# A change to a kernel

A Trainium2 kernel in raw Bass for eight cores. Each change is traced through the code before it is run; then its result is given, and at the end why.

## The inputs

From the reference program:

~~~python
D_MODEL = 1024
BATCH = 8
SEQ = 4096
DEPTH = 1
MEM_LEN = 256
MIX_WIDTH = D_MODEL
A_WIDTH = MIX_WIDTH // 2
B_WIDTH = MIX_WIDTH - A_WIDTH
A_HEADS = 4
A_HEAD_DIM = A_WIDTH // A_HEADS
B_HEADS = 4
CHUNK = 128
CONV_W = 3
IN_A = 2 * A_WIDTH
IN_B = 3 * B_WIDTH
IN_TOTAL = IN_A + IN_B
X_HEADS = 4
X_HEAD_DIM = D_MODEL // X_HEADS
D_FF = ((8 * D_MODEL // 3 + 255) // 256) * 256
EPS = 1e-6
kernel_name = "hybrid_sgu_shortconv_xattn_layer"
def setup_inputs(seed: int = 0) -> dict:
    key = jax.random.key(seed)
    ks = jax.random.split(key, 24)
    f32 = jnp.float32
    nrm = lambda k, shape, scale: jax.random.normal(k, shape, f32) * scale
    gain = lambda k, n: 1.0 + 0.02 * jax.random.normal(k, (n,), f32)
    return {
        "x": jax.random.normal(ks[0], (BATCH, SEQ, D_MODEL), f32),
        "mem": jax.random.normal(ks[1], (BATCH, MEM_LEN, D_MODEL), f32),
        "ln_mix_g": gain(ks[2], D_MODEL),
        "w_in": nrm(ks[3], (D_MODEL, IN_TOTAL), D_MODEL ** -0.5),
        "sgu_ln_g": gain(ks[4], A_WIDTH),
        "sgu_ln_b": nrm(ks[5], (A_WIDTH,), 0.02),
        "w_spatial": nrm(ks[6], (A_HEADS, CHUNK, CHUNK), CHUNK ** -0.5),
        "b_spatial": 1.0 + nrm(ks[7], (A_HEADS, CHUNK), 0.02),
        "conv_w": nrm(ks[8], (CONV_W, B_WIDTH), CONV_W ** -0.5),
        "grp_norm_a": gain(ks[9], A_WIDTH),
        "grp_norm_b": gain(ks[10], B_WIDTH),
        "w_out": nrm(ks[11], (MIX_WIDTH, D_MODEL), MIX_WIDTH ** -0.5),
        "ln_attn_g": gain(ks[12], D_MODEL),
        "ln_mem_g": gain(ks[13], D_MODEL),
        "w_q": nrm(ks[14], (D_MODEL, D_MODEL), D_MODEL ** -0.5),
        "w_kv": nrm(ks[15], (D_MODEL, 2 * D_MODEL), D_MODEL ** -0.5),
        "w_o": nrm(ks[16], (D_MODEL, D_MODEL), D_MODEL ** -0.5),
        "ln_ffn_g": gain(ks[17], D_MODEL),
        "w_gate_up": nrm(ks[18], (D_MODEL, 2 * D_FF), D_MODEL ** -0.5),
        "w_down": nrm(ks[19], (D_FF, D_MODEL), D_FF ** -0.5),
        "ln_final_g": gain(ks[20], D_MODEL),
    }
~~~

## The kernel

This version passes the check below. Parts that the changes do not touch are left out, as marked.

~~~python
import numpy as np
import concourse.bass as bass
import concourse.mybir as mybir
from concourse.bass_utils import run_bass_kernel_spmd
from itertools import count
F32 = mybir.dt.float32
BF16 = mybir.dt.bfloat16
U8 = mybir.dt.uint8
AF = mybir.ActivationFunctionType
ALU = mybir.AluOpType
AX = mybir.AxisListType
D = 1024
SEQ = 4096
T = 512
NS = SEQ // T
MEM = 256
DFF = 2816
KF = DFF // 128
EPS = 1e-6
SLOT = 8192
C_MIX, C_ATT, C_FFN, C_FIN, C_MEM = 0, 8, 16, 24, 32
# ... lines 22 to 27 left out
    def wait_ge(self, sem, n):
        if n > self.seen.get(sem.name, 0):
            self.seen[sem.name] = n
            self.e.wait_ge(sem, n)
def build_program():
    nc = bass.Bass("TRN2", target_bir_lowering=False)
    x_d = nc.dram_tensor("x", [128, NS, 8, T], F32, kind="ExternalInput").ap()
# ... lines 35 to 42 left out
    w_gu_d = nc.dram_tensor("w_gate_up", [11, 128, 2, 8, 256], F32, kind="ExternalInput").ap()
    w_dn_d = nc.dram_tensor("w_down", [8, 128, KF, 128], F32, kind="ExternalInput").ap()
# ... lines 45 to 47 left out
    y_d = nc.dram_tensor("y", [128, NS, 8, T], F32, kind="ExternalOutput").ap()
# ... lines 49 to 75 left out
    o_h = alloc(KF * 1024)
# ... lines 77 to 81 left out
    big = nc.alloc_sbuf_tensor("big", [128, total], U8)
# ... lines 83 to 113 left out
    xs = view(o_x, F32, 3, 8, 512)
    xnA = view(o_xa, BF16, 8, 512)
    xnB = view(o_xb, BF16, 8, 512)
    hb = view(o_h, BF16, KF, 512)
# ... lines 118 to 155 left out
    def bank(b):
        return ps[:, b * 512:(b + 1) * 512]
# ... lines 158 to 162 left out
    (pe_v, pe_u, pe_gc, pe_val, pe_gb, pe_sp, pe_wout, pe_score, pe_tr, pe_vo, pe_gate, pe_up, pe_down, pe_sum,
     pe_E, pe_kv, pe_qk, pe_vof) = sems(
        "pe_v pe_u pe_gc pe_val pe_gb pe_sp pe_wout pe_score pe_tr pe_vo pe_gate pe_up pe_down pe_sum "
# ... lines 166 to 169 left out
        "act_kv act_qk act_vof act_gx")
    (dve_sq0, dve_sx, dve_sf, dve_so, dve_sa, dve_sb, dve_bn, dve_mv, dve_nm, dve_zp, dve_z, dve_t1,
     dve_t2, dve_gb, dve_sm, dve_ga, dve_rw, dve_gx, dve_mx, dve_nb, dve_rc, dve_pn, dve_rv, dve_mul, dve_rd,
     dve_padd, dve_qadd, dve_wt, dve_idb, dve_E, dve_mem, dve_vof) = sems(
        "dve_sq0 dve_sx dve_sf dve_so dve_sa dve_sb dve_bn dve_mv dve_nm dve_zp dve_z dve_t1 "
        "dve_t2 dve_gb dve_sm dve_ga dve_rw dve_gx dve_mx dve_nb dve_rc dve_pn dve_rv dve_mul dve_rd "
        "dve_padd dve_qadd dve_wt dve_idb dve_E dve_mem dve_vof")
    (pool_ones, pool_id0, pool_id, pool_zc, pool_wt) = sems("pool_ones pool_id0 pool_id pool_zc pool_wt")
    (in_cvec, in_wsp, in_bsp, in_mem, in_wv) = sems("in_cvec in_wsp in_bsp in_mem in_wv")
    in_xq = [sems("in_x0a in_x0b in_x0c in_x0d"), sems("in_x1a in_x1b in_x1c in_x1d")]
    in_x = sems("in_xb0 in_xb1 in_xb2")
    out_y = sems("out_y0 out_y1 out_y2")
    out_yl = sems("out_yl0 out_yl1 out_yl2 out_yl3")
    in_r1 = sems("in_r1a in_r1b in_r1c")
    in_r2 = sems("in_r2a in_r2b in_r2c")
# ... lines 185 to 200 stand in the diff
        return view(o_r2 + (g % 3) * SLOT, BF16, *shape)
    P_AT = {("a", 1): 0, ("b", 1): 1, ("a", 2): 2, ("a", 3): 3, ("b", 2): 4, ("b", 3): 5}
    for c_ in range(1, 8):
        P_AT["t", c_] = 5 + c_
        P_AT["f", c_] = 12 + c_
    P_FIRST = {"b": 1, "a": 2, "t": 3, "f": 4}
    def q_at(cls, i):
        if cls == "mem":
            return 0
        if cls == "x":
            return 7 + 14 * (i - 2)
        return 14 + 14 * i if i < NS - 2 else 14 * (NS - 2) + 7 + 7 * (i - NS + 2)
    def q_first(cls, i):
        if cls == "mem":
            return 1
        if cls == "x":
            return 2 * i - 2
        return 3 + 2 * i if i < NS - 2 else 2 * NS - 2 + (i - NS + 2)
# ... lines 219 to 231 left out
    def gu_bank(j, hf):
        if j in (9, 10):
            return 4 + 2 * (j - 9) + hf
        return (2 * j + hf - (4 if j > 10 else 0)) % 3
# ... lines 236 to 238 left out
    with nc.Block() as block:
        @block.tensor
        def _(e):
            pe = Waits(e)
            n_sum = [0]
            def product(out, ws, xk, done, first=None):
                nk = len(ws)
                for k in range(nk):
                    if first is not None:
                        first(k)
                    ins = e.matmul(out, lhsT=ws[k], rhs=xk[k], start=(k == 0), stop=(k == nk - 1))
                ins.then_inc(done, 1)
            def r1(n, k, *shape):
                g = g1(n, k)
                if k >= 8:
                    pe.wait_ge(in_fold[k - 8], 16 * (n - 1))
                else:
                    pe.wait_ge(in_r1[g % 3], 16 * cast1(g))
                return slot1(g, *shape)
            def ring2(g, *shape):
# ... lines 259 to 266 stand in the diff
            xa = [xnA[:, k, :] for k in range(8)]
            xb = [xnB[:, k, :] for k in range(8)]
            xh = [xa, xb]
            def v(n, j):
                w = r1(n, 0, 8, 512)
                pe.wait_ge(dve_sx, 40 + 8 * (n - 1))
                pe.wait_ge(dve_rv, 8 * n - 3 + j)
                if n == 2:
                    pe.wait_ge(dve_mul if j % 2 else act_silu, 10 + j // 2)
                product(bank(4 + j), [xnA[:, k, j * 128:(j + 1) * 128] for k in range(8)],
                        [w[:, k, :] for k in range(8)], pe_v)
            def u(n, m):
                w = r1(n, 1, 8, 512)
                pe.wait_ge(act_gv, 4 * n + m + 1)
                product(bank(4 + m), [w[:, k, m * 128:(m + 1) * 128] for k in range(8)], xa, pe_u)
            def gc(n, m):
# ... lines 283 to 291 left out
                product(bank((4, 5, 6, 5)[m]), [w[:, k, 0:128] for k in range(8)], xa, pe_gc)
            def val(n, m):
# ... lines 294 to 302 left out
                product(bank((5, 6, 7, 6)[m]), [w[:, k, 128:256] for k in range(8)], xa, pe_val)
            def gb(n, m):
# ... lines 305 to 313 left out
                product(bank((6, 7, 4, 7)[m]), [w[:, k, 256:384] for k in range(8)], xa, pe_gb)
# ... lines 315 to 342 left out
            def sum_f(i):
                pe.wait_ge(dve_padd, 20 * i + 20)
                pe.wait_ge(act_tr, 4 * i + 4)
                sum_of(ones, 1)
# ... lines 347 to 363 left out
            def wout(n, m):
# ... lines 365 to 375 left out
                product(bank(4 + m % 4), [w[:, k, mc:mc + 128] for k in range(8)], [ynb[:, k, :] for k in range(8)],
                        pe_wout, first)
            def score(n, t):
# ... lines 379 to 385 left out
                for k in range(8):
                    for hf in range(2):
                        ins = e.matmul(b2[:, hf * 512:(hf + 1) * 512], lhsT=xnA[:, k, t * 128:(t + 1) * 128],
                                       rhs=q[hf][:, k, :], start=(k == 0), stop=(k == 7))
                ins.then_inc(pe_score, 1)
# ... lines 391 to 396 left out
                for k in range(8):
                    ins = e.transpose(b[:, k * 128:(k + 1) * 128], pnb[:, t, k * 128:(k + 1) * 128], idb)
                ins.then_inc(pe_tr, 1)
            def vo(n, m):
                w = r1(n, 10 + m // 4, 8, 512)
                pe.wait_ge(act_tr, 4 * n + 4)
                if m < 4:
                    pe.wait_ge(act_exp, 4 * n + 4)
                else:
                    pe.wait_ge(dve_rv, 8 * n + m - 3)
                mc = (m % 4) * 128
                product(bank(4 + m % 4), [w[:, k, mc:mc + 128] for k in range(8)], [pTk[:, :, k, :] for k in range(8)],
                        pe_vo)
            def g(i, j):
# ... lines 411 to 417 stand in the diff
                        if i == 0:
                            pe.wait_ge(dve_rv, 16)
                        elif n < NS:
                            pe.wait_ge((dve_gb, act_gc, dve_z, dve_gb)[at - 18], 4 * n + (3 if at == 18 else 4))
                        else:
                            pe.wait_ge(dve_rv, 8 * n)
                    elif at < 3:
                        if i == 0:
                            pe.wait_ge(act_vof, 8)
                            pe.wait_ge(dve_vof, 8)
                        else:
                            pe.wait_ge(dve_rd, 8 * i - 2 + at)
# ... lines 430 to 436 stand in the diff
                def first(k):
                    pe.wait_ge(dve_mul, 22 * i + (22 if m or k == 21 else 21))
                product(bank(d_bank(m)), [w[:, k, :] for k in range(KF)], [hb[:, k, :] for k in range(KF)], pe_down,
                        first)
            def sum_x_head(b):
                bank3()
                pe.wait_ge(dve_E, 4 * b)
                for c in range(8):
                    pe.wait_ge(dve_sq0 if c % 2 else act_sq0, 4 * b + c // 2 + 1)
                    ins = e.matmul(bank(3), lhsT=ones, rhs=sq0[:, c, :], start=(c == 0), stop=(c == 7))
                ins.then_inc(pe_sum, 1)
            def sum_head(cls, b, n_add):
                pe.wait_ge(dve_padd, n_add)
                sum_of(ones, ACB_HEAD[cls, b])
            def hv(b, j):
# ... lines 452 to 466 left out
                product(out, [xn[b][:, k, j * 128:(j + 1) * 128] for k in range(8)], [w[:, k, :] for k in range(8)],
                        pe_v, first)
            def hu(b, m):
# ... lines 470 to 482 left out
                product(out, [w[:, k, m * 128:(m + 1) * 128] for k in range(8)], xh[b], pe_u)
            def hgc_(k):
# ... lines 485 to 493 left out
                product(bank(4 if k else 5), [w[:, q, 0:128] for q in range(8)], xh[b], pe_gc)
            def hval(k):
# ... lines 496 to 503 left out
                product(bank(5 if k else 6), [w[:, q, 128:256] for q in range(8)], xh[b], pe_val)
            def hgb(k):
# ... lines 506 to 513 left out
                product(bank(6 if k else 7), [w[:, q, 256:384] for q in range(8)], xh[b], pe_gb)
# ... lines 515 to 525 left out
            def hwout(b, m):
# ... lines 527 to 537 left out
                product(bank(4 + m % 4), [w[:, k, mc:mc + 128] for k in range(8)], hyn[b], pe_wout, first)
            def hscore(b, t):
# ... lines 540 to 546 left out
                for k in range(8):
                    for hf in range(2):
                        ins = e.matmul(b2[:, hf * 512:(hf + 1) * 512], lhsT=xn[b][:, k, t * 128:(t + 1) * 128],
                                       rhs=qkr[hf][:, k, :], start=(k == 0), stop=(k == 7))
                ins.then_inc(pe_score, 1)
# ... lines 552 to 560 left out
            def hvo(b, m):
# ... lines 562 to 570 left out
                product(bank(4 + m % 4), [vor[m // 4][:, k, mc:mc + 128] for k in range(8)],
                        [hpk[b][:, :, k, :] for k in range(8)], pe_vo)
            def kv(c):
# ... lines 574 to 582 left out
                product(bank(c % 8 % 3)[:, 0:MEM], [w[:, k, mc:mc + 128] for k in range(8)],
# ... lines 584 to 596 left out
            def vof(f):
# ... lines 598 to 605 left out
                product(bank(VOF_BANK[f % 5]), [KVT[:, h * 2 + kk, mc * 128:(mc + 1) * 128] for kk in range(2)],
# ... lines 607 to 701 left out
            pe.wait_ge(act_tr, 8)
            sum_head("f", 0, 33)
            for m in range(1, 8):
                hvo(1, m)
            for i in range(NS):
                n = i + 1
                if i == 0:
                    for j in range(8):
                        g(0, j)
                    sum_head("f", 1, 40)
                    g(0, 8)
                    sum_x(2)
                    for j in range(9, 22):
                        g(0, j)
                    for m in range(8):
# ... lines 717 to 725 stand in the diff
                    sum_o(i)
                    break
                for j in range(4):
                    v(n, j)
                u(n, 0)
                u(n, 1)
                sum_o(i - 1)
                u(n, 2)
                u(n, 3)
                g(i, 0)
                gc(n, 0)
                val(n, 0)
                g(i, 1)
                gb(n, 0)
                sp(n, 0)
# ... lines 741 to 768 left out
                for j in range(17, 22):
                    g(i, j)
                score(n, 0)
                sum_t(n)
                d(i, 0)
                score(n, 1)
                if n + 1 < NS:
                    sum_x(n + 1)
                d(i, 1)
                score(n, 2)
                tr(n, 0)
                d(i, 2)
                score(n, 3)
                tr(n, 1)
                d(i, 3)
# ... lines 784 to 794 stand in the diff
            act = Waits(e)
            n_sum = count(1)
            def rstd(s, N, lo=0, hi=512, dst=None):
                k = next(n_sum)
                act.wait_ge(pe_sum, k)
                out = std[:, s, lo:hi] if dst is None else dst
                e.activation(out=out, in_=bank(3)[:, lo:hi], func=AF.Ln, bias=EPS, scale=1.0 / N).then_inc(act_ln, 1)
                act.wait_ge(act_ln, k)
                e.activation(out=out, in_=out, func=AF.Exp, scale=-0.5).then_inc(act_rstd, 1)
            def rstd_first():
                act.wait_ge(pe_sum, next(n_sum))
                for p, (lo, hi) in enumerate(((0, 128), (128, 256), (256, 512))):
                    out = std[:, 0, lo:hi]
                    ins = e.activation(out=out, in_=bank(3)[:, lo:hi], func=AF.Ln, bias=EPS, scale=1.0 / D)
                    if p < 2:
# ... lines 810 to 822 left out
            def square(dst, src, done):
                e.activation(out=dst, in_=src, func=AF.Square).then_inc(done, 1)
# ... lines 825 to 876 left out
            def sqt(n, m):
                act.wait_ge(dve_rw, 8 * n + m + 1)
                p_square("t", n, m, xs[:, n % 3, m, :])
            def sqf(n, m):
                act.wait_ge(dve_rv, 8 * n + m + 1)
                p_square("f", n, m, xs[:, n % 3, m, :])
            def sqx(m, c):
                act.wait_ge(in_x[m % 3], in_xn(m))
                q_square("x", m, c, xs[:, m % 3, c, :])
            def sqo(i, m):
                act.wait_ge(dve_rd, 8 * i + m + 1)
                q_square("o", i, m, xs[:, i % 3, m, :])
            def silu(i, j):
                act.wait_ge(pe_gate, 22 * i + j + 1)
                act.wait_ge(dve_mul, 22 * i + j - 1)
                e.activation(out=sg[:, j % 2, :], in_=bank(gu_bank(j, 0)), func=AF.Silu).then_inc(act_silu, 1)
# ... lines 893 to 900 left out
            def trc(n, t):
                act.wait_ge(pe_tr, 4 * n + t + 1)
                act.wait_ge(pe_vo, 8 * n)
                e.copy(out=pTb[:, t, :], in_=bank(3).bitcast(BF16)).then_inc(act_tr, 1)
            def sqx_head(b, c):
                act.wait_ge(in_xq[b][c // 2], 16)
                act.wait_ge(pe_sum, b)
                square(sq0[:, c, :], xs[:, b, c, :], act_sq0)
# ... lines 909 to 948 left out
            def hsqt(b, m):
                act.wait_ge(dve_rw, 8 * b + m + 1)
                p_square_head("t", b, m, xs[:, b, m, :])
            def hgx(b, m):
                act.wait_ge(dve_rw, 8 * b + m + 1)
                e.activation(out=xn[b][:, m, :], in_=xs[:, b, m, :], func=AF.Copy,
                             scale=cvec[:, C_ATT + m:C_ATT + m + 1]).then_inc(act_gx, 1)
            def hsqf(b, m):
                act.wait_ge(dve_rv, 8 * b + m + 1)
                p_square_head("f", b, m, xs[:, b, m, :])
# ... lines 959 to 970 left out
            def kv(c):
# ... lines 972 to 974 left out
                e.mul(out=KVT[:, c % 8, :], in_=bank(c % 8 % 3)[:, 0:MEM],
                      mul=0.0625 if c < 8 else 1.0).then_inc(act_kv, 1)
# ... lines 977 to 980 left out
            def vof(f):
                act.wait_ge(pe_vof, f + 1)
                act.wait_ge(pe_score, 8)
# ... lines 984 to 1092 left out
                hsqf(1, m)
            for i in range(NS):
                n = i + 1
                if i == 0:
                    for j in range(8):
                        silu(0, j)
                        sqx(2, j)
                    act.wait_ge(dve_sf, 8)
                    rstd(1, D)
                    rstd(0, D)
                    silu(0, 8)
                    for j in range(9, 22):
                        silu(0, j)
                    for m in range(7):
                        sqo(0, m)
# ... lines 1108 to 1117 stand in the diff
                    act.wait_ge(dve_so, 8 * i)
                    rstd(2, D)
                    break
                gv(n, 0)
                sqo(i - 1, 7)
                for j in range(1, 4):
                    gv(n, j)
                for m in range(4):
                    gu(n, m)
                ln(n)
                act.wait_ge(dve_so, 8 * i - 8)
                rstd(2, D)
                for j in range(4):
                    vn(n, j)
                silu(i, 0)
                gc(n, 0)
                tap0(n, 0)
                silu(i, 1)
# ... lines 1136 to 1138 left out
                silu(i, 2)
                gc(n, 1)
                tap0(n, 1)
                silu(i, 3)
# ... lines 1143 to 1145 left out
                silu(i, 4)
                gc(n, 2)
                tap0(n, 2)
                silu(i, 5)
                gc(n, 3)
                sqb(n, 2)
                silu(i, 6)
                tap0(n, 3)
                silu(i, 7)
# ... lines 1155 to 1157 left out
                silu(i, 8)
                nx = n + 1 < NS
                silu(i, 9)
                silu(i, 10)
                sqt(n, 0)
                sqt(n, 1)
                for q in range(2, 8):
                    silu(i, 9 + q)
                    sqt(n, q)
                for j in range(17, 22):
                    silu(i, j)
                    if nx and j < 21:
                        sqx(n + 1, 2 * j - 34)
                        sqx(n + 1, 2 * j - 33)
                rstd(0, D, 0, 4, rst[:, n % 2, :])
                exps(n, 0)
                if nx:
                    rstd(0, D)
                sqo(i, 0)
                exps(n, 1)
                sqo(i, 1)
                exps(n, 2)
                trc(n, 0)
                sqo(i, 2)
                exps(n, 3)
                trc(n, 1)
                sqo(i, 3)
# ... lines 1185 to 1195 stand in the diff
            n_sum = count(1)
            def tt(out, a_, b_, op, done):
                e.tensor_tensor(out=out, in0=a_, in1=b_, op=op).then_inc(done, 1)
            def p_add(cls, n, c):
                k = 20 * n + P_AT[cls, c]
                dve.wait_ge(act_psq, k + 1)
                s = 0 if cls in "at" else 1
                if c == 1:
                    dve.wait_ge(act_p0, 4 * n + P_FIRST[cls])
                elif (cls, c) in (("a", 2), ("b", 2)):
                    dve.wait_ge(dve_padd, 20 * n + P_AT[cls, 1] + 1)
                else:
                    dve.wait_ge(dve_padd, k)
                last = 3 if cls in "ab" else 7
                tt(acb[:, s, :] if c == last else acc[:, s, :], acc[:, s, :], sqp[:, k % 2, :], ALU.add, dve_padd)
            def q_add(cls, i, c, cols=512):
                k = q_at(cls, i) + c - 1
                dve.wait_ge(act_qsq, k + 1)
                if c == 1:
                    dve.wait_ge(act_q0, q_first(cls, i))
                else:
                    dve.wait_ge(dve_qadd, k)
                dst = acb[:, 3 if cls == "o" else 2, 0:cols] if c == 7 else acc[:, 2, 0:cols]
                tt(dst, acc[:, 2, 0:cols], sqq[:, k % 2, 0:cols], ALU.add, dve_qadd)
            def rstd():
                return next(n_sum)
            def scaled(dst, src, col, s, k, done, cols=512):
                dve.wait_ge(act_rstd, k)
                e.scalar_tensor_tensor(out=dst, in0=src, scalar=cvec[:, col:col + 1], in1=std[:, s, 0:cols],
                                       op0=ALU.mult, op1=ALU.mult).then_inc(done, 1)
            def scale_f(n, k, c):
                if n == 0:
                    dve.wait_ge(pe_score, 8)
                dve.wait_ge(pe_up, 22 * n)
                dve.wait_ge(dve_rv, 8 * n + c + 1)
                scaled(xnB[:, c, :], xs[:, n % 3, c, :], C_FFN + c, 1, k, dve_sf)
            def scales_f(n, k):
                for c in range(8):
                    scale_f(n, k, c)
            def scale_x(m, k, c):
                dve.wait_ge(pe_score, 4 * m)
                dve.wait_ge(in_x[m % 3], in_xn(m))
                scaled(xnA[:, c, :], xs[:, m % 3, c, :], C_MIX + c, 0, k, dve_sx)
# ... lines 1239 to 1248 stand in the diff
                    dve.wait_ge(dve_ga, 4 * n + c + 1)
                    scaled(ynb[:, c, :], ub[:, c, :], C_GA + c, 0, k, dve_sa)
            def scales_b(n, k):
                dve.wait_ge(pe_vo, 8 * n)
                for c in range(4):
                    dve.wait_ge(dve_gb, 4 * n + c + 1)
                    scaled(ynb[:, 4 + c, :], ybb[:, c, :], C_GB + c, 1, k, dve_sb)
            def st(n, j):
                dve.wait_ge(act_gv, 4 * n + j + 1)
                e.bn_stats(out=st6[:, j, :], in_=(hvg[n] if n < 2 else vgb)[:, j, :]).then_inc(dve_bn, 1)
                dve.wait_ge(dve_bn, 4 * n + j + 1)
                e.bn_aggr(out=mv[:, n % 2, j, :], in_=st6[:, j, :]).then_inc(dve_mv, 1)
            def ln(n):
                dve.wait_ge(dve_mv, 4 * n + 4)
                dve.wait_ge(act_ls, 2 * n + 2)
# ... lines 1264 to 1274 left out
            def taps(n, m):
# ... lines 1276 to 1282 left out
                for jj, done in ((1, dve_t1), (2, dve_t2)):
                    if jj == 2:
                        dve.wait_ge(dve_t1, k)
                    e.scalar_tensor_tensor(out=yb, in0=zt[:, jj:jj + 512],
                                           scalar=cvec[:, C_CW + jj * 4 + m:C_CW + jj * 4 + m + 1], in1=yb,
                                           op0=ALU.mult, op1=ALU.add).then_inc(done, 1)
# ... lines 1289 to 1305 left out
            def rw(n, m):
                dve.wait_ge(pe_wout, 8 * n + m + 1)
                xm = xs[:, n % 3, m, :]
# ... lines 1309 to 1314 left out
            def mx(n, t):
                k = 4 * n + t + 1
                dve.wait_ge(pe_score, k)
# ... lines 1318 to 1334 left out
            def rv(n, m):
                dve.wait_ge(pe_vo, 8 * n + m + 1)
                xm = xs[:, n % 3, m, :]
                tt(xm, bank(4 + m % 4), xm, ALU.add, dve_rv)
            def mul(i, j):
                dve.wait_ge(pe_up, 22 * i + j + 1)
                dve.wait_ge(act_silu, 22 * i + j + 1)
                dve.wait_ge(pe_down, 8 * i)
                tt(hb[:, j, :], bank(gu_bank(j, 1)), sg[:, j % 2, :], ALU.mult, dve_mul)
            def rd(i, m):
                dve.wait_ge(pe_down, 8 * i + m + 1)
                xm = xs[:, i % 3, m, :]
                tt(xm, bank(d_bank(m)), xm, ALU.add, dve_rd)
# ... lines 1348 to 1357 left out
            def sqx_head(b):
                for c in range(1, 8, 2):
                    dve.wait_ge(in_xq[b][c // 2], 16)
                    dve.wait_ge(pe_sum, b)
                    tt(sq0[:, c, :], xs[:, b, c, :], xs[:, b, c, :], ALU.mult, dve_sq0)
            def scales_x_head(b, k):
                for p, (lo, hi) in enumerate(((0, 128), (128, 256), (256, 512))):
# ... lines 1365 to 1368 left out
                    for c in range(8):
                        e.scalar_tensor_tensor(out=xn[b][:, c, lo:hi], in0=xs[:, b, c, lo:hi],
# ... lines 1371 to 1384 left out
            def htaps(k):
# ... lines 1386 to 1392 left out
                for jj, done in ((1, dve_t1), (2, dve_t2)):
                    if jj == 2:
                        dve.wait_ge(dve_t1, k + 1)
                    e.scalar_tensor_tensor(out=yb, in0=zt[:, jj:jj + 512],
                                           scalar=cvec[:, C_CW + jj * 4 + m:C_CW + jj * 4 + m + 1], in1=yb,
                                           op0=ALU.mult, op1=ALU.add).then_inc(done, 1)
# ... lines 1399 to 1416 left out
            def hscales_a(b, k):
                s = 0 if b == 0 else 2
                dve.wait_ge(pe_sp, 7 + b)
                for c in range(4):
                    scaled(hyn[b][c], hub[b][:, c, :], C_GA + c, s, k, dve_sa)
            def hscales_b(b, c, k):
                s = 1 if b == 0 else 0
                dve.wait_ge(dve_sa, 4)
                scaled(hyn[b][4 + c], hyb[b][:, c, :], C_GB + c, s, k, dve_sb)
            def hrw(b, m):
                dve.wait_ge(pe_wout, 8 * b + m + 1)
                xm = xs[:, b, m, :]
                tt(xm, bank(4 + m % 4), xm, ALU.add, dve_rw)
            def vof(f):
                dve.wait_ge(pe_vof, f + 1)
                dve.wait_ge(pe_score, 8)
# ... lines 1433 to 1457 left out
            for c in range(1, 8):
                q_add("mem", 0, c, MEM)
            ln(1)
            k_mem = rstd()
            for k in range(8):
# ... lines 1463 to 1473 left out
                if k == 2:
                    for c in range(8):
                        scaled(memn[:, c, :], memT[:, c, :], C_MEM + c, 2, k_mem, dve_mem, MEM)
# ... lines 1477 to 1511 left out
            pn(1, 1)
            mx(1, 3)
            pn(1, 2)
            for f in range(1, 8, 2):
                vof(f)
            pn(1, 3)
            for f in range(9, 16, 2):
                vof(f)
            for m in range(8):
                rv(0, m)
                if m > 1:
                    p_add_head("f", 0, m - 1)
            p_add_head("f", 0, 7)
            rv(1, 0)
# ... lines 1526 to 1534 stand in the diff
            for i in range(NS):
                n = i + 1
                if i == 0:
                    for j in range(9):
                        mul(0, j)
                        if 1 <= j < 8:
                            q_add("x", 2, j)
                    kf = rstd()
                    k = rstd()
                    for j in range(9, 22):
                        mul(0, j)
                        if j >= 14:
                            scale_x(2, k, j - 14)
                    scales_f(1, kf)
                    for m in range(7):
                        rd(0, m)
                        if m:
                            q_add("o", 0, m)
# ... lines 1553 to 1565 stand in the diff
                            q_add("o", i, m)
                    k = rstd()
                    scales_o(i, k)
                    break
                st(n, 0)
                rd(i - 1, 7)
                st(n, 1)
                st(n, 2)
                q_add("o", i - 1, 7)
                st(n, 3)
                ln(n)
                k = rstd()
                scales_o(i - 1, k)
                mul(i, 0)
                z(n, 0)
                taps(n, 0)
                mul(i, 1)
# ... lines 1583 to 1585 left out
                mul(i, 2)
# ... lines 1587 to 1589 left out
                mul(i, 3)
# ... lines 1591 to 1594 left out
                mul(i, 4)
# ... lines 1596 to 1599 left out
                mul(i, 5)
                gb(n, 2)
                p_add("b", n, 2)
                mul(i, 6)
                z(n, 3)
                taps(n, 3)
                mul(i, 7)
# ... lines 1607 to 1612 left out
                mul(i, 8)
                nx = n + 1 < NS
                mul(i, 9)
                mul(i, 10)
                rw(n, 0)
                rw(n, 1)
                for q in range(2, 8):
                    mul(i, 9 + q)
                    rw(n, q)
                    p_add("t", n, q - 1)
                mul(i, 17)
                p_add("t", n, 7)
                if nx:
                    q_add("x", n + 1, 1)
                for j in range(18, 21):
                    mul(i, j)
                    if nx:
                        q_add("x", n + 1, 2 * j - 34)
                        q_add("x", n + 1, 2 * j - 33)
                mul(i, 21)
                rt()
                if nx:
                    kx = rstd()
                mx(n, 0)
                pn(n, 0)
                rd(i, 0)
                mx(n, 1)
                pn(n, 1)
                rd(i, 1)
                q_add("o", i, 1)
                mx(n, 2)
                rd(i, 2)
                pn(n, 2)
                q_add("o", i, 2)
                mx(n, 3)
                rd(i, 3)
                pn(n, 3)
                q_add("o", i, 3)
                if nx:
# ... lines 1652 to 1668 stand in the diff
            def load1(g, src, *shape):
                e.dma_start(out=slot1(g, *shape), in_=src).then_inc(in_r1[g % 3], 16)
            def load2(i, k):
                q = g2(i, k)
                if k < 11:
# ... lines 1674 to 1681 stand in the diff
                load1(g1(n, 2 + k), w_cv_d[k], 8, 384)
            def load_wo(n, k):
                load1(g1(n, 6 + k), w_out_d[k], 8, 512)
            def once(g, src, *shape):
                e.dma_start(out=slot2(g, *shape), in_=src).then_inc(in_r2[g % 3], 16)
            e.memset(ones, 1.0).then_inc(pool_ones, 1)
            pool.wait_ge(in_xq[0][1], 16)
            w = slot1(0, 8, 512)
            e.dma_start(out=w[:, 0:4, :], in_=w_vu_d[0][:, 0:4, :]).then_inc(in_wv, 16)
            e.dma_start(out=w[:, 4:8, :], in_=w_vu_d[0][:, 4:8, :]).then_inc(in_r1[0], 16)
            load_vu(0, 1)
            load_cv(0, 0)
            e.memset(ident, 0.0).then_inc(pool_id0, 1)
            pool.wait_ge(pool_id0, 1)
            e.affine_select(out=ident, in_=ident, pattern=[[-1, 128]], compare_op=ALU.not_equal, fill=1.0, base=0,
# ... lines 1697 to 1709 left out
            pool.wait_ge(dve_mem, 8)
            once(2, w_qT_d[0], 4, 1024)
            pool.wait_ge(pe_gb, 2)
            load_cv(0, 3)
            pool.wait_ge(pe_kv, 4)
            once(3, w_qT_d[1], 4, 1024)
            pool.wait_ge(pe_gb, 4)
            load_wo(0, 0)
            pool.wait_ge(pe_gb, 6)
            load_wo(0, 1)
            pool.wait_ge(pe_kv, 8)
            once(4, w_v_d[0], 8, 512)
            pool.wait_ge(pe_qk, 8)
            once(5, w_v_d[1], 8, 512)
# ... lines 1724 to 1734 stand in the diff
            load2(0, 0)
            pool.wait_ge(pe_vof, 8)
            load2(0, 1)
            pool.wait_ge(pe_vof, 16)
            load2(0, 2)
            for k in range(6, 9):
                pool.wait_ge(pe_up, 2 * k - 10)
                load2(0, k)
            pool.wait_ge(pe_up, 8)
            load_vu(2, 0)
            pool.wait_ge(pe_up, 10)
            load_vu(2, 1)
            pool.wait_ge(pe_up, 12)
            load_cv(2, 0)
            for k in range(9, 14):
                pool.wait_ge(pe_up, 2 * k - 4)
                load2(0, k)
            for k in range(14, 19):
                pool.wait_ge(pe_down, k - 13)
                load2(0, k)
            for k in range(3):
                pool.wait_ge(pe_down, 6 + k)
                load2(1, k)
# ... lines 1758 to 1763 stand in the diff
                    pool.wait_ge(pe_u, 4 * n + 4)
                    load_cv(n, 2)
                pool.wait_ge(pe_up, 22 * i + 2)
                load2(i, 3)
                if mix:
                    pool.wait_ge(pe_gb, 4 * n + 1)
                    load_cv(n, 3)
                pool.wait_ge(pe_up, 22 * i + 4)
                load2(i, 4)
                if mix:
                    pool.wait_ge(pe_gb, 4 * n + 2)
                    load_wo(n, 0)
                pool.wait_ge(pe_up, 22 * i + 6)
                load2(i, 5)
                if mix:
                    pool.wait_ge(pe_gb, 4 * n + 3)
                    load_wo(n, 1)
                for k in range(6, 14):
                    pool.wait_ge(pe_up, 22 * i + 2 * k - 4)
                    load2(i, k)
# ... lines 1784 to 1808 stand in the diff
            def x_load(m):
                e.dma_start(out=xs[:, m % 3], in_=x_d[:, m]).then_inc(in_x[m % 3], 16)
            def fold_load(n, k):
                q = g1(n, 8 + k)
                sp.wait_ge(out_fold[k], 16)
                e.dma_start(out=slot1(q, 8, 512), in_=fold_d[k]).then_inc(in_fold[k], 16)
            e.dma_start(out=cvec, in_=cvec_d).then_inc(in_cvec, 16)
            for b in range(2):
                for q in range(4):
                    e.dma_start(out=xs[:, b, 2 * q:2 * q + 2, :],
                                in_=x_d[:, b, 2 * q:2 * q + 2, :]).then_inc(in_xq[b][q], 16)
                if b == 0:
                    e.dma_start(out=wTf, in_=wspT_d).then_inc(in_wsp, 16)
                    e.dma_start(out=bspb, in_=bspb_d).then_inc(in_bsp, 16)
                    sp.wait_ge(in_wv, 16)
# ... lines 1824 to 1834 left out
            for i in range(1, NS):
                n = i + 1
                sp.wait_ge(dve_so, 8 * i)
                e.dma_start(out=y_d[:, i - 1], in_=xs[:, (i - 1) % 3]).then_inc(out_y[(i - 1) % 3], 16)
                if n == NS:
                    break
# ... lines 1841 to 1844 left out
                if i + 2 < NS:
# ... lines 1846 to 1849 left out
                sp.wait_ge(pe_score, 4 * n + 4)
                fold_load(n, 3)
            for c in range(4):
                sp.wait_ge(dve_so, 8 * NS - 6 + 2 * c)
                e.dma_start(out=y_d[:, NS - 1, 2 * c:2 * c + 2, :],
                            in_=xs[:, (NS - 1) % 3, 2 * c:2 * c + 2, :]).then_inc(out_yl[c], 16)
            for b in range(3):
                sp.wait_ge(out_y[b], 16 * len(range(b, NS - 1, 3)))
# ... lines 1858 to 1860 left out
def _host_layout(inputs):
# ... lines 1862 to 1883 left out
    dn = f(inputs["w_down"]).reshape(KF, 128, 8, 128).transpose(2, 1, 0, 3)
# ... lines 1885 to 1892 left out
    for b in range(8):
        d = dict(shared)
        d["x"] = f(x[b].reshape(NS, T, 8, 128).transpose(3, 0, 2, 1))
# ... lines 1896 to 1905 left out
~~~

## The check

Each version is built for the chip and then run in the instruction-level simulator with its race detector on. The run must end, and the outputs must be finite and agree with the reference within bounds. A version can fail by a data race, a semaphore race, a deadlock, NaN or inf, wrong values, a read of memory that it has not written, or a refusal by the build. The simulator fills memory that was never written with NaN and refuses most reads of bytes that still belong to an earlier tile. The race detector takes semaphore waits and drains, with what follows from them, as order. Queue order serves between TensorE's matmuls and transposes, except in the row-tile case below; on another engine it does not order a compute instruction's write after an earlier compute instruction's read, whatever the distance. It also counts as data races, when nothing orders them, two engines on one PSUM bank and 32-partition quadrant, reads included; two matmuls from different row tiles of one tiling mode into one bank and quadrant; and two Pool instructions in which different Q7 cores both read or both write the same 16 partitions, the cores being counted from each operand's start partition. A wait on an engine's compute instruction covers its earlier compute instructions. Most reads of SBUF or PSUM bytes last written under another tensor's name are refused, padding included.

## Change 1, to the kernel above

~~~diff
--- before.py
+++ after.py
@@ -185,16 +185,20 @@
     in_fold = sems("in_fold0 in_fold1 in_fold2 in_fold3")
     out_fold = sems("out_fold0 out_fold1 out_fold2 out_fold3")
     LENT = (3, 4, 5)
+    LAST1 = [k for k in range(19) if k // 3 % 2 == 0]
+    LAST2 = [k for k in range(19) if k // 3 % 2]
     def g1(n, k):
         return k if n == 0 else 11 + 12 * (n - 2) + k
-    def g1_lent(k):
-        return 8 + LENT.index(k)
+    def g1_lent(i, k):
+        return 8 + LENT.index(k) if i == 0 else 11 + 12 * (NS - 2) + LAST1.index(k)
+    def lent(i, k):
+        return k in LENT if i == 0 else i == NS - 1 and k in LAST1
     def cast1(g):
-        return sum(1 for q in range(g % 3, g + 1, 3) if q < 11 or (q - 11) % 12 < 8)
+        return sum(1 for q in range(g % 3, g + 1, 3) if q < 11 or q >= 11 + 12 * (NS - 2) or (q - 11) % 12 < 8)
     def g2(i, k):
         if i == 0:
             return 8 + k - sum(1 for q in LENT if q < k)
-        return 24 + 19 * (i - 1) + k
+        return 24 + 19 * (i - 1) + (k if i < NS - 1 else LAST2.index(k))
     def slot1(g, *shape):
         return view(o_r1 + (g % 3) * SLOT, BF16, *shape)
     def slot2(g, *shape):
@@ -259,8 +263,8 @@
                 pe.wait_ge(in_r2[g % 3], 16 * (g // 3 + 1))
                 return slot2(g, *shape)
             def r2(i, k, *shape):
-                if i == 0 and k in LENT:
-                    g = g1_lent(k)
+                if lent(i, k):
+                    g = g1_lent(i, k)
                     pe.wait_ge(in_r1[g % 3], 16 * cast1(g))
                     return slot1(g, *shape)
                 return ring2(g2(i, k), *shape)
@@ -411,7 +415,8 @@
                 n = i + 1
                 w = r2(i, j // 2, 2, 8, 256)
                 q = (j % 2) * 128
-                pe.wait_ge(dve_sf, 8 * i + 8)
+                def scaled(k):
+                    pe.wait_ge(dve_sf, 8 * i + k + 1)
                 for hf, done in ((0, pe_gate), (1, pe_up)):
                     at = 2 * j + hf
                     if j in (9, 10):
@@ -430,7 +435,7 @@
                     else:
                         back = at - 3 if at < 18 or at > 24 else at - 7
                         pe.wait_ge(dve_mul if back % 2 else act_silu, 22 * i + back // 2 + 1)
-                    product(bank(gu_bank(j, hf)), [w[:, hf, k, q:q + 128] for k in range(8)], xb, done)
+                    product(bank(gu_bank(j, hf)), [w[:, hf, k, q:q + 128] for k in range(8)], xb, done, scaled)
             def d(i, m):
                 w = r2(i, 11 + m, KF, 128)
                 pe.wait_ge(dve_rd, 8 * i + m - 2 if m >= 3 else 0)
@@ -717,9 +722,10 @@
                         d(0, m)
                     continue
                 if n == NS:
-                    g(i, 0)
+                    for j in range(9):
+                        g(i, j)
                     sum_o(i - 1)
-                    for j in range(1, 22):
+                    for j in range(9, 22):
                         g(i, j)
                     for m in range(8):
                         d(i, m)
@@ -784,11 +790,17 @@
                 tr(n, 2)
                 d(i, 4)
                 tr(n, 3)
-                d(i, 5)
+                if n + 1 < NS:
+                    d(i, 5)
                 for m in range(8):
                     vo(n, m)
-                d(i, 6)
-                sum_f(n)
+                if n + 1 == NS:
+                    d(i, 5)
+                    sum_f(n)
+                    d(i, 6)
+                else:
+                    d(i, 6)
+                    sum_f(n)
                 d(i, 7)
         @block.scalar
         def _(e):
@@ -1108,10 +1120,11 @@
                     continue
                 if n == NS:
                     sqo(i - 1, 7)
-                    silu(i, 0)
+                    for j in range(9):
+                        silu(i, j)
                     act.wait_ge(dve_so, 8 * i - 8)
                     rstd(2, D)
-                    for j in range(1, 22):
+                    for j in range(9, 22):
                         silu(i, j)
                     for m in range(8):
                         sqo(i, m)
@@ -1185,11 +1198,14 @@
                 trc(n, 2)
                 sqo(i, 4)
                 trc(n, 3)
-                sqo(i, 5)
+                if nx:
+                    sqo(i, 5)
                 for m in range(8):
                     sqf(n, m)
-                sqo(i, 6)
+                sqo(i, 6 if nx else 5)
                 rstd(1, D)
+                if not nx:
+                    sqo(i, 6)
         @block.vector
         def _(e):
             dve = Waits(e)
@@ -1239,10 +1255,12 @@
             def scales_x(m, k):
                 for c in range(8):
                     scale_x(m, k, c)
+            def scale_o(i, k, c):
+                dve.wait_ge(dve_rd, 8 * i + c + 1)
+                scaled(xs[:, i % 3, c, :], xs[:, i % 3, c, :], C_FIN + c, 2, k, dve_so)
             def scales_o(i, k):
                 for c in range(8):
-                    dve.wait_ge(dve_rd, 8 * i + c + 1)
-                    scaled(xs[:, i % 3, c, :], xs[:, i % 3, c, :], C_FIN + c, 2, k, dve_so)
+                    scale_o(i, k, c)
             def scales_a(n, k):
                 dve.wait_ge(pe_vo, 8 * n)
                 for c in range(4):
@@ -1526,9 +1544,11 @@
             k = rstd()
             rv(1, 1)
             for m in range(2, 8):
-                scale_f(0, k, m - 2)
                 if m < 4:
-                    scale_f(0, k, m + 4)
+                    scale_f(0, k, 2 * m - 4)
+                    scale_f(0, k, 2 * m - 3)
+                else:
+                    scale_f(0, k, m)
                 rv(1, m)
                 p_add_head("f", 1, m - 1)
             p_add_head("f", 1, 7)
@@ -1553,13 +1573,16 @@
                     continue
                 if n == NS:
                     rd(i - 1, 7)
+                    q_add("o", i - 1, 6)
                     mul(i, 0)
                     q_add("o", i - 1, 7)
-                    mul(i, 1)
+                    for j in range(1, 9):
+                        mul(i, j)
                     k = rstd()
-                    scales_o(i - 1, k)
-                    for j in range(2, 22):
+                    for j in range(9, 22):
                         mul(i, j)
+                        if 13 <= j < 21:
+                            scale_o(i - 1, k, j - 13)
                     for m in range(8):
                         rd(i, m)
                         if m:
@@ -1652,17 +1675,27 @@
                     scales_x(n + 1, kx)
                 rd(i, 4)
                 q_add("o", i, 4)
-                rd(i, 5)
-                q_add("o", i, 5)
+                if nx:
+                    rd(i, 5)
+                    q_add("o", i, 5)
                 for m in range(8):
                     rv(n, m)
                     if m > 1:
                         p_add("f", n, m - 1)
                 p_add("f", n, 7)
-                rd(i, 6)
-                q_add("o", i, 6)
                 k = rstd()
-                scales_f(n, k)
+                if nx:
+                    rd(i, 6)
+                    q_add("o", i, 6)
+                    scales_f(n, k)
+                else:
+                    rd(i, 5)
+                    for c in range(4):
+                        scale_f(n, k, c)
+                    rd(i, 6)
+                    q_add("o", i, 5)
+                    for c in range(4, 8):
+                        scale_f(n, k, c)
         @block.gpsimd
         def _(e):
             pool = Waits(e)
@@ -1674,8 +1707,11 @@
                     e.dma_start(out=slot2(q, 2, 8, 256), in_=w_gu_d[k]).then_inc(in_r2[q % 3], 16)
                 else:
                     e.dma_start(out=slot2(q, KF, 128), in_=w_dn_d[k - 11]).then_inc(in_r2[q % 3], 16)
-            def lend(k):
-                load1(g1_lent(k), w_gu_d[k], 2, 8, 256)
+            def lend(i, k):
+                if k < 11:
+                    load1(g1_lent(i, k), w_gu_d[k], 2, 8, 256)
+                else:
+                    load1(g1_lent(i, k), w_dn_d[k - 11], KF, 128)
             def load_vu(n, k):
                 load1(g1(n, k), w_vu_d[k], 8, 512)
             def load_cv(n, k):
@@ -1724,11 +1760,11 @@
             pool.wait_ge(pe_qk, 16)
             once(6, w_o_d[0], 8, 512)
             pool.wait_ge(pe_gb, 8)
-            lend(3)
+            lend(0, 3)
             pool.wait_ge(pe_wout, 12)
-            lend(4)
+            lend(0, 4)
             pool.wait_ge(pe_wout, 16)
-            lend(5)
+            lend(0, 5)
             pool.wait_ge(pe_kv, 12)
             once(7, w_o_d[1], 8, 512)
             pool.wait_ge(pe_kv, 16)
@@ -1758,6 +1794,17 @@
             for i in range(1, NS):
                 n = i + 1
                 mix = n < NS
+                if not mix:
+                    for k in range(6, 19):
+                        if k < 17:
+                            pool.wait_ge(pe_up, 22 * i + 2 * k - 10)
+                        else:
+                            pool.wait_ge(pe_down, 8 * i + k - 16)
+                        if k in LAST1:
+                            lend(i, k)
+                        else:
+                            load2(i, k)
+                    break
                 if mix:
                     pool.wait_ge(pe_v, 4 * n + 4)
                     load_cv(n, 1)
@@ -1784,25 +1831,31 @@
                 for k in range(14, 17):
                     pool.wait_ge(pe_down, 8 * i + k - 13)
                     load2(i, k)
+                pool.wait_ge(pe_score, 4 * n + 4)
                 if n + 1 < NS:
-                    pool.wait_ge(pe_score, 4 * n + 4)
                     load_vu(n + 1, 0)
+                else:
+                    lend(n, 0)
                 for k in range(17, 19):
                     pool.wait_ge(pe_down, 8 * i + k - 13)
                     load2(i, k)
+                pool.wait_ge(pe_vo, 8 * n + 4)
                 if n + 1 < NS:
-                    pool.wait_ge(pe_vo, 8 * n + 4)
                     load_vu(n + 1, 1)
-                if i + 1 < NS:
                     pool.wait_ge(pe_down, 8 * i + 6)
                     load2(i + 1, 0)
-                if n + 1 < NS:
                     pool.wait_ge(pe_vo, 8 * n + 8)
                     load_cv(n + 1, 0)
-                if i + 1 < NS:
                     for k in range(1, 3):
                         pool.wait_ge(pe_down, 8 * i + 6 + k)
                         load2(i + 1, k)
+                else:
+                    lend(n, 1)
+                    pool.wait_ge(pe_vo, 8 * n + 8)
+                    lend(n, 2)
+                    for k in range(3, 6):
+                        pool.wait_ge(pe_down, 8 * i + 3 + k)
+                        load2(n, k)
         @block.sync
         def _(e):
             sp = Waits(e)
~~~

### Trace

1. The hunks in order.
- Index functions: `LAST1`, `LAST2`, `g1_lent(i,k)`, `lent`, `cast1`, `g2`. They alter ring indices for i = 0 and i = 7.
- `r2`: uses `lent`.
- `g`: the wait on `dve_sf` becomes one per k, through `first`.
- PE, n == NS: `g(7,0..8)` now precede `sum_o(6)`.
- PE, n = 7: `d(6,5)` goes after the `vo`s, and `sum_f(7)` before `d(6,6)`.
- ACT, n == NS: `silu(7,0..8)` come before `rstd(2)`.
- ACT, n = 7: `sqo(6,5)` follows the `sqf`s, and `sqo(6,6)` follows `rstd(1)`.
- DVE: `scale_o` is split out; the `scale_f(0,..)` order changes; the n == NS and n = 7 tails are reordered.
- Pool: `lend(i,k)`, a last-pass loop, and prefetches at i = 6. Semaphores `in_r1`, `in_r2`.

2. Ring indices. `LAST1` = 0,1,2,6,7,8,12,13,14,18 and `LAST2` = 3,4,5,9,10,11,15,16,17. With NS = 8, mixer n = 7 ends at g1 = 71+11 = 82, so the lent slabs take 83..92. Pass 6 of ring 2 takes 119..137, and `g2(7,k)` gives 138..146. Both runs are contiguous. `ring2` waits for `16 * (g // 3 + 1)`, which still counts every load.

3. Does `cast1` count the new loads exactly? For q = 83..90 the old term (q-11)%12 < 8 held; for 91 and 92 it is 8 and 9, and the new `q >= 11 + 12 * (NS - 2)` includes them. Fold entries 79..82 give 8..11 and stay excluded; they increment `in_fold`. The first n = 0 load increments `in_r1[0]` by 16 once, with its other half on `in_wv`. The counts agree.

4. Prefetches at i = 6, n = 7. `lend(7,0)` is g 83, slot 2, last held by 80 (k = 9). `vo` reads `r1(n, 10 + m // 4)`, so 81 and 82 serve `vo` and the score folds lie below. The guard is `pe_score` at `4 * n + 4` = 32, all scores finished. `lend(7,1)` is 84, slot 0, after 81, guarded by `pe_vo` 60 (m = 0..3 done). `lend(7,2)` is 85, slot 1, after 82, guarded by `pe_vo` 64. PE waited for the fold DMA before reading, so the SP write is also ordered before the Pool write. Ring 2: 138, 139, 140 replace 135, 136, 137, that is k = 16, 17, 18 of pass 6, read by `d(6,5)`, `d(6,6)`, `d(6,7)`. The waits are `8 * i + 3 + k` = 54, 55, 56. Exact.

5. Last-pass loop, i = 7. k = 6: g 86 replaces 83 (k = 0), read by j = 0,1; the wait is `pe_up` 154+2. k = 9: 141 replaces 138 (k = 3), wait 154+8, j = 6,7 finished. k = 12: 89 replaces 86 (k = 6), wait 154+14. k = 16: 145 replaces 142 (k = 10), wait 154+22. k = 17: 146 replaces 143 (k = 11), read by `d(7,0)`, wait `pe_down` 57. k = 18: 92 replaces 89 (k = 12), read by `d(7,1)`, wait 58. Gate and up share one slab, and `pe_up` is the later of the two. At most one load per slot semaphore is in flight, because PE has waited for the previous one before the increment that releases Pool. This meets the Trainium skill's DMA warning about two in-flight DMAs sharing a semaphore.

6. Sizes and legality. `load1(..., KF, 128)` is 22*128*2 = 5632 bytes and the gate slab 8192, both within `SLOT`. The fp32-to-bf16 cast stays on Pool, which the Trainium skill's DMA page requires. The views lie in the one tensor `big`. Closed.

7. Does the per-k wait match the write order? PE waits for `8 * i + k + 1` before reading `xb[k]`, so chunk c must be the (c + 1)-th increment. The old head order was 0,6,1,7,2,3,4,5, which would have been wrong. The new one: m = 2 gives 0,1; m = 3 gives 2,3; m = 4..7 gives 4,5,6,7. `scales_f` ascends, and n = 7 runs 0..3 and then 4..7. Overwriting `xnB` is still guarded by `pe_up` at 22n, or `pe_score` 8 for n = 0. The bank waits for at 0..2 (`dve_rd`, or `act_vof`/`dve_vof`) stand on their own, so nothing printed needed the full `dve_sf` count.

8. Cycle at the end of n = 7? PE: d4, tr3, vo 0..7, d5, sum_f, d6, d7. DVE: rd4, q_add 4, the `rv`s with p_adds, rd5, scale_f 0..3, rd6, q_add 5, scale_f 4..7. ACT: the `sqf`s, sqo 5, rstd(1), sqo 6.
`d(6,5)` needs `dve_rd` 51, `rd(6,2)`, which is earlier. `rd(6,5)` needs d5, after `vo`; `sqo(6,5)` needs only that `rd`. `sum_f` needs the p_adds and `act_tr`; `rstd(1)` follows; `scale_f` 0..3 go. d6 needs `rd(6,3)`, so `rd(6,6)` proceeds. `q_add("o",6,5)` needs sqo 5, done. Pool's loads for k = 16, 17, 18 wait for `pe_down` 51, 52, 53, all before `vo`. No cycle.

9. The q pipeline. For i = 6 the indices are 91..97. `sqq` has two halves; the line in which `q_square` waits for its half is left out. Even under a strict wait on the preceding add, add 5 does not need sqo 6, and add 6 (now after `rd(6,7)`) does not need sqo 7. The adds run 5, 6, 7 in order, so `dve.wait_ge(dve_qadd, k)` is met. Index 6 is neither lost nor doubled: the old call at the tail is under `nx`, and one replaces it in the n == NS branch.

10. Last pass. The sum order is sum_t(7), sum_f(7), sum_o(6), sum_o(7) on PE; ACT calls `rstd` in that order, and DVE takes its counts in that order. `g(7,0..8)` use banks 0..2 and `sum_o` uses bank 3. `silu` and `mul` 0..8 run on both engines before either needs that sum, so PE is not held. The banks at j = 0,1 need `dve_rd` 54, 55, 56; DVE issues `rd(6,7)` first. `sum_o(6)` needs add 7, issued after `mul(7,0)`, which needs only g(7,0) and silu 0, before `sum_o`.

11. Does delaying `scale_o(6,c)` break std 2, `xs` or `acb`? ACT's earlier `rstd(2)` waits for `dve_so` 48, when `scales_o(5)` is complete; the final one waits for 56, reached at j = 20. `scale_o` writes `xs[:, 0]` only after `act_rstd` k, which is later on ACT than the `sqo(6,*)` reads, and that wait covers them. `rd(7,m)` touches `xs[:, 1]`. Adds for o,7 write `acb[:, 3]` after DVE has waited for that rstd, hence after PE's read. SP's store of block 6 waits for 56, and the final stores take 58, 60, 62, 64 with c ascending.

12. Early `rstd(1)` at n = 7 overwrites std 1. ACT has passed `dve_rd` 54 in `sqo(6,5)`, and that `rd` follows every `rv(7,*)`, hence the earlier `scales_b(7)` on DVE. The bank 3 predecessor, `tr`, is released by `act_tr` 32 in `sum_f`.

13. Weighing. No fault was found. The riskiest new access is the lent slabs in ring 1: the slot reuse 80→83 closes on `pool.wait_ge(pe_score, 4 * n + 4)`, those by 84 and 85 on `pe_vo` 60 and 64, those by 86..91 on `22 * i + 2 * k - 10` and that by 92 on `pe_down` 58. The per-k `dve_sf` wait closes on the reordered `scale_f(0, ...)`. Residual doubt rests on left-out lines such as `q_square` and `bank3`. The forecast is a pass.

Verdict before the run: it passes the check (chance of passing: 90 in 100).

### Result

The version passed the check. It also gave the right result on a Trainium2 chip.

## Why change 1 passed

A near version failed with a data race:

~~~text
RaceCondition: Single-core race (core 0)
READ(big) without proper synchronization with prior op WRITE(big) which is DVE instruction #283, but this READ is only synchronized with DVE instructions through #281.
Prior Instruction I-11964 : DVE TensorScalarPtr out=[dt.bfloat16@big_set+46656:[[106176, 128], [1, 512]]] in=[dt.float32@big_set+9504:[[53088, 128], [1, 512]], dt.float32@big_set+146:[[53088, 128], [1, 1]], dt.float32@big_set+6432:[[53088, 128], [1, 512]]] op0=AluOpType.mult reverse0=False op1=AluOpType.mult reverse1=False apply_transpose=False is_tensor_scalar_addr=False is_scalar_tensor_tensor=True is_tensor_tensor_scan=False negate_second_output=False  update:S[dve_sf]++1
[cut]
~~~

From that version to this one:

~~~diff
--- before.py
+++ after.py
@@ -1545,7 +1545,9 @@
             rv(1, 1)
             for m in range(2, 8):
-                scale_f(0, k, m - 2)
                 if m < 4:
-                    scale_f(0, k, m + 4)
+                    scale_f(0, k, 2 * m - 4)
+                    scale_f(0, k, 2 * m - 3)
+                else:
+                    scale_f(0, k, m)
                 rv(1, m)
                 p_add_head("f", 1, m - 1)
~~~

The riskiest point is the finer wait in `g`: `pe.wait_ge(dve_sf, 8 * i + k + 1)` lets the matmul on `xb[k]` start once k + 1 scalings of `xnB` are counted. A count names no chunk, so this holds only if chunk k is the (k + 1)-th `scale_f` of its pass. For pass 0 the reordered loop makes it so: m = 2 issues chunks 0, 1; m = 3 issues 2, 3; m = 4 to 7 issue 4 to 7. `scales_f` ascends for the middle passes, and the last mixer block runs `range(4)` and then `range(4, 8)`.

The near version kept `scale_f(0, k, m - 2)` with `scale_f(0, k, m + 4)`, which gives 0, 6, 1, 7, 2, 3, 4, 5. There the second and third counts stand for chunks 6 and 1, so the wait for chunk 2 is met at three counts, before chunk 2 is written. The message fits: a DVE write that increments `dve_sf` (#283), and a reader synchronised only through #281. The reading instruction is cut, so the exact pair is inferred: likely a `g(0, 0)` matmul on `xb[2]` against the scaling of chunk 2. In the near version that scaling is issued two DVE instructions after `rv(1, 3)`, with one `p_add_head` between, which matches #281 and #283. PE has probably waited for `rv(1, 3)` already, to reuse bank 7 in `hvo(1, 7)` (its waits are left out), and chunk 1 is written before that `rv`. The kernel before the change kept the old order safely, because `g` waited for `dve_sf` at `8 * i + 8`, all eight chunks. The ordering rule comes from the code and the message.

The trace in hindsight. The forecast was right. Step 7 decided it: it recounted the old order 0,6,1,7,2,3,4,5, saw that the per-k wait would be wrong with it, and closed on the new ascending order, which is the near version's failure. One remark in step 1 is false: the index functions leave the ring indices for i = 0 as they were and alter only those for i = 7. Step 9 rested on the left-out line in which `q_square` waits for its half of `sqq`, and steps 10 and 12 on the left-out waits of `bank3`; the passing run raised no race there in the simulator. The result also settles, for the simulator, the ring counts of steps 2 to 5 and the absence of a cycle in step 8.

To carry over. When a wait for a whole group is split into one wait per element on a shared counting semaphore, list the producer's issue order in every pass, the first and last included, and check that element k is the (k + 1)-th increment.
